# A change to a kernel

A Trainium2 kernel in Tile. Each change is traced through the code before it is run; then its result is given, and at the end why.

## The inputs

From the reference program:

~~~python
D_MODEL = 1024
BATCH = 1
SEQ = 512
DEPTH = 2
N_EVEN = (DEPTH + 1) // 2
N_ODD = DEPTH // 2
RMS_EPS = 1e-6
MLA_HEADS = 8
MLA_NOPE = 64
MLA_ROPE = 32
MLA_V = 64
Q_LORA = 384
KV_LORA = 256
ROPE_BASE = 10000.0
Q_BLOCK = 128
MLA_OUT = MLA_HEADS * MLA_V
MLA_COLS = Q_LORA + KV_LORA + MLA_ROPE
RWKV_HEAD = 64
RWKV_DIM = D_MODEL // 2
RWKV_HEADS = RWKV_DIM // RWKV_HEAD
DECAY_LORA = 64
AAA_LORA = 64
GATE_LORA = 128
RWKV_GN_EPS = RWKV_HEAD * 1e-5
RWKV_COLS = 3 * RWKV_DIM + DECAY_LORA + AAA_LORA + GATE_LORA
IN_EVEN = MLA_COLS + RWKV_COLS
MIX_EVEN = MLA_OUT + RWKV_DIM
HG_K = 128
HG_HEADS = D_MODEL // HG_K
HG_V = D_MODEL // HG_HEADS
HG_QK_DIM = HG_HEADS * HG_K
HG_V_DIM = HG_HEADS * HG_V
HG_CHUNK = 32
IN_ODD = 2 * HG_QK_DIM + 2 * HG_V_DIM
FFN_HIDDEN = -(-8 * D_MODEL // (3 * 256)) * 256
kernel_name = 'hybrid_mla_rwkv7_hgrn2_adaln'
_first_inputs = setup_inputs
~~~

The reference program's inputs, by name, type and shape:

~~~text
x: float32 [1, 512, 1024]
c: float32 [1, 1024]
positions: int32 [1, 512]
ada_w: float32 [2, 1024, 6144]
ada_b: float32 [2, 6144]
norm_mix: float32 [2, 1024]
norm_ffn: float32 [2, 1024]
w_in_even: float32 [1, 1024, 2464]
mla_q_norm: float32 [1, 384]
mla_w_uq: float32 [1, 384, 768]
mla_kv_norm: float32 [1, 256]
mla_w_ukv: float32 [1, 256, 1024]
rwkv_mu: float32 [1, 1792]
rwkv_w0: float32 [1, 512]
rwkv_w2: float32 [1, 64, 512]
rwkv_a0: float32 [1, 512]
rwkv_a2: float32 [1, 64, 512]
rwkv_g2: float32 [1, 128, 512]
rwkv_k_k: float32 [1, 512]
rwkv_k_a: float32 [1, 512]
rwkv_r_k: float32 [1, 8, 64]
rwkv_ln_w: float32 [1, 512]
rwkv_ln_b: float32 [1, 512]
w_out_even: float32 [1, 1024, 1024]
w_in_odd: float32 [1, 1024, 4096]
hg_lb_logits: float32 [2, 1024]
hg_out_norm: float32 [1, 128]
w_out_odd: float32 [1, 1024, 1024]
ffn_w_gate: float32 [2, 1024, 2816]
ffn_w_up: float32 [2, 1024, 2816]
ffn_w_down: float32 [2, 2816, 1024]
final_norm: float32 [1024]
~~~

## The kernel

This version passes the check below. Parts that the changes do not touch are left out, as marked.

~~~python
from contextlib import ExitStack
from itertools import cycle
import numpy as np
import concourse.bass as bass
import concourse.tile as tile
from concourse import mybir
F32 = mybir.dt.float32
F32R = mybir.dt.float32r
I32 = mybir.dt.int32
NX = 2
MJ, MK = 2, 1
HEAD_OUT = (1, 2, 2, 3)
ADA_A = [1, 2, 1, 0]
ADA_H = [1, 3, 2, 2, 5, 2, 1, 4]
BF16 = mybir.dt.bfloat16
U8 = mybir.dt.uint8
AF = mybir.ActivationFunctionType
ALU = mybir.AluOpType
AX = mybir.AxisListType
PSUM = bass.MemoryType.PSUM
P = 128
T = 512
D = 1024
KT = 8
NB = 4
HID = 2816
HT = 22
C_DEC = float(np.exp(-0.5))
EPS = 1e-6
SCALE = 96.0 ** -0.5
NEG = -1.0e30
TWO_PI = 6.283185307179586
PI2_A = 6.28125
MAGIC = 12582912.0
def _cut(v, bits):
    m, e = np.frexp(v)
    return float(np.ldexp(np.floor(m * 2.0 ** bits), e - bits))
PI2_B = _cut(TWO_PI - PI2_A, 11)
PI2_C = float(np.float32(TWO_PI - PI2_A - PI2_B))
INV_FREQ = np.array([
    1.0, 0.5623413324356079, 0.3162277638912201, 0.17782793939113617, 0.10000000149011612,
    0.05623412877321243, 0.03162277862429619, 0.017782794311642647, 0.009999999776482582,
    0.005623413249850273, 0.003162277862429619, 0.0017782794311642647, 0.0010000000474974513,
    0.000562341301701963, 0.0003162277862429619, 0.00017782794020604342], np.float32)
class Cols:
    def __init__(self):
        self.at, self.n = {}, 0
    def add(self, name, n):
        self.at[name] = (self.n, n)
        self.n += n
PRM = Cols()
for _n, _k in (("ada_b", 96), ("norm_mix", 16), ("norm_ffn", 16), ("final_norm", 8),
               ("q_norm", 3), ("kv_norm", 2), ("mu", 14), ("w0", 4), ("a0", 4), ("k_k", 4),
               ("k_a", 4), ("r_k", 4), ("ln_b", 4), ("ln_w", 4), ("lb", 16), ("out_norm", 1)):
    PRM.add(_n, _k)
CST = Cols()
for _n, _k in (("ident", 128), ("cent", 128), ("BB", 128), ("B2", 2)):
    CST.add(_n, _k)
MSK = Cols()
for _n, _k in (("rw", 256), ("hg", 80), ("diag", 32)):
    MSK.add(_n, _k)
def _const_arrays():
    c = np.zeros((P, CST.n), np.float32)
    m = np.zeros((P, MSK.n), np.float32)
    i = np.arange(P)
    def put(a, cols, name, v):
        o, n = cols.at[name]
        a[:, o:o + n] = v
    put(c, CST, "ident", np.eye(P))
    causal = np.where(np.arange(T)[None] <= i[:, None] + 3 * P, 0.0, NEG).astype(np.float32)
    put(c, CST, "BB", i[:, None] // 64 == i[None] // 64)
    put(c, CST, "cent", np.eye(P) - (i[:, None] // 64 == i[None] // 64) / 64.0)
    e = (i[:64, None] % 32 == i[None] % 32).astype(np.float32)
    put(c, CST, "B2", np.stack([i < 64, i >= 64], 1))
    s, t = i[:, None] % 64, i[None] % 64
    even = np.where(i[None] < 64, s <= t, s < t)
    odd = np.where(i[None] < 64, s < t, s <= t)
    put(m, MSK, "rw", np.concatenate([even, odd], 1))
    s = i[:, None]
    lv = []
    s, j = s % 32, np.arange(32)
    for b in (1, 2, 4, 8, 16):
        tr = j[(j // b) % 2 == 1][None]
        lv.append((s // b + 1 == tr // b) & ((s // b) % 2 == 0))
    put(m, MSK, "hg", np.concatenate(lv, 1))
    put(m, MSK, "diag", s == j[None])
    return c, m, e, causal
def _build(tc, I, out, dbg=None):
    nc = tc.nc
    with ExitStack() as ctx:
        _body(ctx, tc, nc, I, out, dbg or {})
def _body(ctx, tc, nc, I, out, dbg):
    V, S_, G, TE = nc.vector, nc.scalar, nc.gpsimd, nc.tensor
    cnt = [0]
    def nm(s):
        cnt[0] += 1
        return f"{s}_{cnt[0]}"
    def pools(stack, *specs, space=None):
        def make(bufs, n=T, dt=F32):
            tag = nm("p")
            kw = {"space": space} if space else {}
            pool = stack.enter_context(tc.tile_pool(name=tag, bufs=bufs, **kw))
            return lambda d=None: pool.tile([P, n], d or dt, tag=tag, name=nm("t"))
        return [make(*sp) if isinstance(sp, tuple) else make(sp) for sp in specs]
    cp = ctx.enter_context(tc.tile_pool(name="cp", bufs=1))
    WR, WH, WL = pools(ctx, (2, 1024), (2, 1024, F32R), (2, 1024, F32R))
    tp = ctx.enter_context(tc.tile_pool(name="tp", bufs=8))
    X_, = pools(ctx, 8)
    TB = {1: 4, 2: 4, 4: 8, 8: 6}
    def t_(n, dt=F32, own=""):
        return tp.tile([P, n], dt, tag=f"t{n}{own}", name=nm("t"), bufs=4 if own else TB[n])
    def dump(name, ap):
        if name in dbg:
            nc.sync.dma_start(out=dbg[name], in_=ap)
    def load(pool, name, n, dt=F32):
        t = pool.tile([P, n], dt, name="c_" + name)
        nc.sync.dma_start(out=t, in_=I[name])
        return t
    cond = cp.tile([P, D], F32, name="cond")
    nc.sync.dma_start(out=cond[0:1], in_=I["c"])
    condT = load(cp, "cT", KT)
    cst = cp.tile([P, CST.n], F32, name="cst")
    nc.sync.dma_start(out=cst[:, :P], in_=I["cst"][:, :P])
    xT = [X_() for _ in range(KT)]
    for k in range(KT):
        nc.sync.dma_start(out=xT[k], in_=I["xT"][k])
    prm = load(cp, "prm", PRM.n)
    ones, means = cp.tile([P, 1], F32, name="ones"), cp.tile([P, 2], F32, name="means")
    V.memset(ones, 1.0)
    V.memset(means[:, 0:1], 1.0 / 256)
    V.memset(means[:, 1:2], 1.0 / 384)
    msk = cp.tile([P, MSK.n], U8, name="msk")
    def pr(name, j=0, n=1):
        o, _ = PRM.at[name]
        return prm[:, o + j:o + j + n]
    def cs_(name):
        o, n = CST.at[name]
        return cst[:, o:o + n]
    def mk(name, j=0, n=None):
        o, w = MSK.at[name]
        return msk[:, o + j:o + j + (n or w)]
    ident = cs_("ident")
    blk = lambda b: slice(b * P, (b + 1) * P)
    c4 = lambda t: t.rearrange("p (c t) -> p c t", c=4)
    c8 = lambda t: t.rearrange("p (c t) -> p c t", c=8)
    def split(raw, hi, lo, n=T):
        S_.copy(hi[:, :n], raw[:, :n])
        V.tensor_tensor(out=lo[:, :n], in0=raw[:, :n], in1=hi[:, :n].bitcast(F32), op=ALU.subtract)
    wsets, wnext = [(WR, WH, WL)], [0]
    def wload(ap, n, keep=False):
        wnext[0] += 1
        R, H, L = wsets[wnext[0] % len(wsets)]
        raw = R()
        nc.sync.dma_start(out=raw[:, :n], in_=ap)
        hi, lo = H(), L()
        split(raw, hi, lo, n)
        return (hi, lo, raw) if keep else (hi, lo)
    def mm3(ps, w, offs, xs, first=True, last=True):
        n = len(offs)
        hi, lo = w
        for q, o in enumerate(offs):
            xh, xl = xs[q]
            a, b = hi[:, o:o + P], lo[:, o:o + P]
            TE.matmul(ps, a, xh, start=first and q == 0, stop=False)
            TE.matmul(ps, b, xh, start=False, stop=False)
            TE.matmul(ps, a, xl, start=False, stop=last and q == n - 1)
    OFF = [k * P for k in range(KT)]
    early = []
    def dense(PA, ap, xs):
        w = early.pop(0) if early else wload(ap, len(xs) * P)
        ps = PA()
        mm3(ps, w, OFF[:len(xs)], xs)
        return ps
    def rsqrt(src, n, mul, add, cap=None, own=""):
        v = t_(n, own=own)
        V.tensor_scalar(out=v, in0=src, scalar1=mul, scalar2=add, op0=ALU.mult, op1=ALU.add)
        y = t_(n, I32, own)
        V.tensor_scalar(out=y, in0=v.bitcast(I32), scalar1=-0.5, scalar2=float(0x5F3759DF), op0=ALU.mult, op1=ALU.add)
        y = y.bitcast(F32)
        a = t_(n, own=own)
        V.scalar_tensor_tensor(out=a, in0=y, scalar=-0.5, in1=y, op0=ALU.mult, op1=ALU.mult)
        V.tensor_tensor(out=a, in0=a, in1=v, op=ALU.mult)
        z = t_(n, own=own)
        V.scalar_tensor_tensor(out=z, in0=a, scalar=1.5, in1=y, op0=ALU.add, op1=ALU.mult)
        V.tensor_tensor(out=a, in0=z, in1=z, op=ALU.mult)
        V.tensor_tensor(out=a, in0=a, in1=v, op=ALU.mult)
        V.scalar_tensor_tensor(out=v, in0=a, scalar=-10.0 / 3.0, in1=a, op0=ALU.add, op1=ALU.mult)
        V.tensor_scalar(out=v, in0=v, scalar1=0.375, scalar2=1.875, op0=ALU.mult, op1=ALU.add)
        y = t_(n, own=own)
        V.tensor_tensor(out=y, in0=z, in1=v, op=ALU.mult)
        if cap is not None:
            V.tensor_single_scalar(out=y, in_=y, scalar=cap, op=ALU.min)
        return y
    def transpose4(ps, src):
        for b in range(NB):
            TE.transpose(ps[:, blk(b)], src[:, blk(b)], ident)
    class Stats:
        def __init__(self, n, alloc):
            self.n, self.alloc, self.acc, self.last = n, alloc, None, None
        def close(self):
            V.tensor_tensor(out=self.acc, in0=self.acc, in1=self.last, op=ALU.add)
            self.last = None
        def add(self, x):
            if self.acc is None:
                self.acc = self.last
            elif self.last is not None:
                V.tensor_tensor(out=self.acc, in0=self.acc, in1=self.last, op=ALU.add)
            self.last = self.alloc()
            S_.activation(self.last, x, AF.Square)
        def end(self, PB):
            ps = PB()
            ts = [t for t in (self.acc, self.last) if t is not None]
            for t in ts:
                for b in range(NB):
                    TE.matmul(ps[:, b:b + 1], t[:, blk(b)], ones, start=t is ts[0] and b == 0,
                              stop=t is ts[-1] and b == NB - 1)
            return rsqrt(ps[:, :NB], NB, 1.0 / self.n, EPS)
    def token_bc(y, PB):
        ps = PB()
        for b in range(NB):
            TE.matmul(ps[:, blk(b)], y[:, b:b + 1].to_broadcast([P, P]), ident, start=b == 0, stop=b == NB - 1)
        return ps
    S_.activation(cond[0:1], cond[0:1], AF.Silu)
    S_.activation(condT, condT, AF.Silu)
    half_b = cp.tile([P, 96], F32, name="half_b")
    V.tensor_single_scalar(out=half_b, in_=pr("ada_b", 0, 96), scalar=0.5, op=ALU.mult)
    mods = [cp.tile([P, 48], F32, name=f"mod{l}") for l in range(2)]
    gA = [[cp.tile([P, KT], F32, name=f"gA{l}{s}") for s in range(2)] for l in range(2)]
    def ada(l, j, alloc):
        a = t_(2, own="a")
        n, q = 0, 0
        while n < D:
            w = alloc()
            m = w.shape[1]
            nc.sync.dma_start(out=w, in_=I[f"ada{l}"][j, :, n:n + m])
            V.scalar_tensor_tensor(out=w, in0=w, scalar=1.0, in1=cond[:, n:n + m],
                                   op0=ALU.mult, op1=ALU.mult, accum_out=a[:, q:q + 1])
            n, q = n + m, q + 1
        i = 48 * l + j
        if q == 1:
            scales(l, j, a[:, 0:1], bias=pr("ada_b", i))
        else:
            scales(l, j, a, bias=half_b[:, i:i + 1], accum_out=mods[l][:, j:j + 1])
    def ada_pe(l, j, ap, w, ps):
        nc.sync.dma_start(out=w, in_=ap)
        for k in range(KT):
            TE.matmul(ps, w[:, blk(k)], condT[:, k:k + 1], start=k == 0, stop=k == KT - 1)
        scales(l, j, ps, bias=pr("ada_b", 48 * l + j))
    def scales(l, j, src, **kw):
        mod = mods[l][:, j:j + 1]
        S_.activation(mod if "accum_out" not in kw else src, src, AF.Identity, **kw)
        for s, name, o in ((0, "norm_mix", 8), (1, "norm_ffn", 32)):
            if o <= j < o + 8:
                g = pr(name, 8 * l + j - o)
                S_.activation(gA[l][s][:, j - o:j - o + 1], mod, AF.Identity, scale=g, bias=g)
    def mod_tile(l, s, k, rb, M_, H_):
        sh = 24 * s + k
        u = M_()
        V.scalar_tensor_tensor(out=u, in0=xT[k], scalar=gA[l][s][:, k:k + 1], in1=rb, op0=ALU.mult, op1=ALU.mult)
        b = mods[l][:, sh:sh + 1]
        hi, lo = H_(), H_()
        S_.activation(hi, u, AF.Identity, bias=b)
        V.scalar_tensor_tensor(out=lo, in0=u, scalar=b, in1=hi.bitcast(F32), op0=ALU.add, op1=ALU.subtract)
        return hi, lo
    def norm_h(l, s, y, M_, H_, PB):
        rb = token_bc(y, PB)
        return [mod_tile(l, s, k, rb, M_, H_) for k in range(KT)]
    def residual(ps, k, gate, stats):
        V.scalar_tensor_tensor(out=xT[k], in0=ps, scalar=gate, in1=xT[k], op0=ALU.mult, op1=ALU.add)
        if stats:
            stats.add(xT[k])
    def ahead(l, s, ap, nxt, xg, ps, bp, rb):
        hi, lo, raw = wload(ap, D, keep=True)
        for k in range(KT):
            mm3(ps, (hi, lo), [k * P], [xg[k]], first=k == 0, last=k == KT - 1)
        for k in range(KT):
            TE.matmul(bp[:, 0:1], raw[:, blk(k)], mods[l][:, 24 * s + k:24 * s + k + 1],
                      start=k == 0, stop=k == KT - 1)
        b = t_(1, own="b")
        S_.copy(b, bp[:, 0:1])
        early.extend(wload(n, D) for n in nxt)
        def end():
            w = WR()
            t, rbs = w[:, :T], w[:, T:]
            S_.copy(rbs, rb)
            V.tensor_tensor(out=t, in0=ps, in1=rbs, op=ALU.mult)
            return t, b, rbs
        return end
    def scaled(l, s, k, alloc):
        g = gA[l][s][:, k:k + 1]
        hi, lo = alloc(), alloc()
        S_.activation(hi, xT[k], AF.Copy, scale=g)
        V.scalar_tensor_tensor(out=lo, in0=xT[k], scalar=g, in1=hi.bitcast(F32), op0=ALU.mult, op1=ALU.subtract)
        return hi, lo
    def ffn(l, rb, first, extra=(), nxt=None):
        with ExitStack() as st:
            M_, A_, AD = pools(st, 8, (22, T, F32R), (2, 1024))
            PA = lambda: next(banks)()
            todo = list(extra)
            due = [0.0]
            def more(n):
                due[0] += n
                while todo and due[0] >= 1:
                    due[0] -= 1
                    ada(*todo.pop(0), AD)
            hs = [mod_tile(l, 1, k, rb, M_, H_) for k in range(KT)]
            first = first()
            stats = Stats(D, M_)
            nh = HT // 2
            xg = []
            for half in range(2):
                acts = []
                for j in range(half * nh, half * nh + nh):
                    sg = M_()
                    if j == 0:
                        S_.activation(sg, first[0], AF.Silu, bias=first[1])
                    else:
                        S_.activation(sg, dense(PA, I[f"fg{l}"][j], hs), AF.Silu)
                    V.tensor_tensor(out=sg, in0=dense(PA, I[f"fu{l}"][j], hs), in1=sg, op=ALU.mult)
                    hi, lo = A_(), A_()
                    split(sg, hi, lo)
                    acts.append((hi, lo))
                    more(MJ)
                for k in range(KT):
                    ps = PA()
                    o = half * nh * P
                    mm3(ps, wload(I[f"fd{l}"][k, :, o:o + 6 * P], 6 * P), OFF[:6], acts[:6], last=False)
                    mm3(ps, wload(I[f"fd{l}"][k, :, o + 6 * P:o + nh * P], 5 * P), OFF[:5], acts[6:], first=False)
                    residual(ps, k, mods[l][:, 40 + k:41 + k], half and stats)
                    if half and nxt is not None:
                        xg.append(scaled(l + 1, 0, k, H_))
                    more(MK)
            rb = token_bc(stats.end(PB), PB)
            return rb, ahead(l + 1, 0, nxt[0], nxt[1:], xg, PA(), PB(), rb) if nxt is not None else None
    later = iter(range(16, 40))
    def gates(n, alloc):
        for _ in range(n):
            ada(0, next(later), alloc)
    with ExitStack() as l0:
        AB, RP, M_ = pools(l0, (1, 8 * 1024), 21, 20)
        HR = lambda: M_(F32R)
        lp = l0.enter_context(tc.tile_pool(name="lp", bufs=1))
        yh = [None] * KT
        pairs = [None] * 4
        e_all = lp.tile([P, 32], F32, name="e_all")
        bv = [lp.tile([P, T], F32, name=f"bv{p}") for p in range(4)]
        causal = lp.tile([P, T], BF16, name="causal")
        trig = lp.tile([P, T], F32, name="trig")
        onesr = M_()[0:1, :P]
        V.memset(onesr, 1.0)
        with ExitStack() as st:
            PC, = pools(st, 2, space=PSUM)
            for q in range(2):
                ps, cq = PC(), cond[:, q * T:(q + 1) * T]
                TE.matmul(ps, onesr, cq[0:1], start=True, stop=True)
                (V.tensor_copy if q else S_.copy)(cq, ps)
            n = NB * 16
            w, full = M_(), M_()
            pos, freq = full[:, :NB].bitcast(I32), w[:, 2 * n:2 * n + 16]
            nc.sync.dma_start(out=pos, in_=I["pos"])
            nc.sync.dma_start(out=freq, in_=I["freq"])
            posf = t_(4)
            V.tensor_copy(posf, pos)
            ang, turns = w[:, :n], w[:, n:2 * n]
            V.tensor_tensor(out=ang.rearrange("p (b f) -> p b f", b=NB), in0=posf.unsqueeze(2).to_broadcast([P, NB, 16]),
                            in1=freq.unsqueeze(1).to_broadcast([P, NB, 16]), op=ALU.mult)
            def reduce(turn, consts):
                V.tensor_scalar(out=turns, in0=ang, scalar1=1.0 / turn, scalar2=MAGIC, op0=ALU.mult, op1=ALU.add)
                V.tensor_scalar(out=turns, in0=turns, scalar1=-MAGIC, scalar2=None, op0=ALU.add)
                for c in consts:
                    V.scalar_tensor_tensor(out=ang, in0=turns, scalar=-c, in1=ang, op0=ALU.mult, op1=ALU.add)
            reduce(TWO_PI * 4096.0, [c * 4096.0 for c in (PI2_A, PI2_B, PI2_C)])
            reduce(TWO_PI, (PI2_A, PI2_B, PI2_C))
            small = ang.rearrange("p (b f) -> p b f", b=NB)
            ang, turns = full[:, :4 * n], full[:, 4 * n:]
            big = ang.rearrange("p (b s f) -> p b s f", b=NB, s=4)
            V.tensor_scalar(out=big[:, :, 0:2], in0=small.unsqueeze(2).to_broadcast([P, NB, 2, 16]),
                            scalar1=float(np.float32(np.pi / 2)), scalar2=None, op0=ALU.add)
            V.tensor_scalar(out=big[:, :, 2], in0=small, scalar1=-1.0, scalar2=None, op0=ALU.mult)
            V.tensor_copy(big[:, :, 3], small)
            reduce(TWO_PI, (TWO_PI,))
            V.tensor_scalar(out=ang, in0=ang, scalar1=3.1415925, scalar2=-3.1415925, op0=ALU.min, op1=ALU.max)
            sin = M_()
            S_.activation(sin.rearrange("p (b w s) -> p b w s", b=NB, w=2),
                          ang.rearrange("p (b s) -> p b s", b=NB).unsqueeze(2).to_broadcast([P, NB, 2, 64]), AF.Sin)
            ps = PC()
            transpose4(ps, sin)
            S_.copy(trig, ps)
            dump("trig", trig)
        A_all = AB()
        A5 = A_all.rearrange("p (e g w q f) -> p e g w q f", e=2, g=4, w=2, q=4)
        A4 = [A5[:, :, c // 2, c % 2] for c in range(8)]
        chunk = lambda t, c: t[c // 4][:, (c // 2 % 2) * 256 + (c % 2) * P:(c // 2 % 2) * 256 + (c % 2) * P + P]
        SCA, = pools(l0, (1, 1024))
        with ExitStack() as ph:
            RT, = pools(ph, 9)
            pp = ph.enter_context(tc.tile_pool(name="pp", bufs=1))
            omu = pp.tile([P, 14], F32, name="omu")
            V.tensor_scalar(out=omu, in0=pr("mu", 0, 14), scalar1=-1.0, scalar2=1.0, op0=ALU.mult, op1=ALU.add)
            oka = pp.tile([P, 4], F32, name="oka")
            V.tensor_scalar(out=oka, in0=pr("k_a", 0, 4), scalar1=-1.0, scalar2=1.0, op0=ALU.mult, op1=ALU.add)
            rst = pp.tile([P, T], F32, name="rst")
            G.memset(rst, 1.0)
            G.memset(c8(rst)[:, :, 0:1], 0.0)
            def shifted(j, ps, alloc):
                o = alloc()
                S_.activation(o, ps, AF.Copy, scale=omu[:, j:j + 1])
                V.scalar_tensor_tensor(out=o[:, 1:], in0=ps[:, :T - 1], scalar=pr("mu", j), in1=o[:, 1:],
                                       op0=ALU.mult, op1=ALU.add)
                return o
            hs = []
            with ExitStack() as st:
                PA, PP = pools(st, 6, 2, space=PSUM)
                ss, cols = PP(), PP()
                for k in range(KT):
                    sq = M_()
                    S_.activation(sq, xT[k], AF.Square)
                    for b in range(NB):
                        TE.matmul(ss[:, b:b + 1], sq[:, blk(b)], ones, start=k == 0 and b == 0,
                                  stop=k == KT - 1 and b == NB - 1)
                rb = token_bc(rsqrt(ss[:, :NB], NB, 1.0 / D, EPS), PP)
                ps6 = [PA() for _ in range(6)]
                for k in range(KT):
                    for j in (8 + k, k):
                        if k < 2:
                            i = 2 * k + (j < 8)
                            ada_pe(0, j, I["ada0p"][i], A_all[:, 1024 * i:1024 * i + 1024], cols[:, i:i + 1])
                        else:
                            ada(0, j, RP)
                    hs.append(mod_tile(0, 0, k, rb, M_, HR))
                    w = wload(I["win0a"][k], 768)
                    for j in range(6):
                        mm3(ps6[j], w, [j * P], [hs[k]], first=k == 0, last=k == KT - 1)
                pre = {j: shifted(j, ps6[j], RT if j == 0 else RP if j in (1, 4) else X_) for j in (5, 4, 0, 2, 3, 1)}
            G.memset(A_all, 0.0)
            PS, PT, PO = pools(l0, 2, 1, 1, space=PSUM)
            PP, PA1, PA2 = pools(ph, 1, 1, 2, space=PSUM)
            banks = cycle((PA2, PA2, PA1))
            PA = lambda: next(banks)()
            nc.sync.dma_start(out=cst[:, P:], in_=I["cst"][:, P:])
            g2 = load(lp, "g2", T)
            w = RT()
            nc.sync.dma_start(out=w, in_=I["causal"])
            V.tensor_copy(causal, w)
            w2a2 = load(pp, "w2a2", T)
            for o in range(0, MSK.n, T):
                n = min(T, MSK.n - o)
                w = RT()
                nc.sync.dma_start(out=w[:, :n], in_=I["msk"][:, o:o + n])
                V.tensor_copy(msk[:, o:o + n], w[:, :n])
            def rw_prep(p, d, wa):
                k, r, v = d["k"], d["r"], d["v"]
                zw = PT()
                TE.matmul(zw, w2a2[0:64, blk(p)], wa[0:64], start=True, stop=True)
                sw = RT()
                S_.activation(sw, zw, AF.Sigmoid, bias=pr("w0", p))
                za = PO()
                TE.matmul(za, w2a2[64:128, blk(p)], wa[64:128], start=True, stop=True)
                a = RT()
                S_.activation(a, za, AF.Sigmoid, bias=pr("a0", p))
                cs = RT()
                S_.activation(cs, k, AF.Square, scale=pr("k_k", p))
                ss = PP()
                for b in range(NB):
                    TE.matmul(ss[:, 2 * b:2 * b + 2], cs[:, blk(b)], cs_("B2"), start=b == 0, stop=b == NB - 1)
                ri = rsqrt(ss[:, :8], 8, 1.0, 0.0, cap=1e12)
                V.tensor_copy(c8(cs), ri.unsqueeze(2).to_broadcast([P, 8, 64]))
                yield
                rb = PP()
                transpose4(rb, cs)
                kk = RT()
                V.scalar_tensor_tensor(out=kk, in0=k, scalar=pr("k_k", p), in1=rb, op0=ALU.mult, op1=ALU.mult)
                pi = RT()
                V.tensor_tensor_scan(pi, rst, sw, 0.0, ALU.mult, ALU.add)
                mid = t_(8)
                V.tensor_copy(mid.unsqueeze(2), c8(pi)[:, :, 31:32])
                V.tensor_tensor(out=c8(pi), in0=c8(pi), in1=mid.unsqueeze(2).to_broadcast([P, 8, 64]),
                                op=ALU.subtract)
                pw = sw
                S_.activation(pw, pi, AF.Exp, scale=-C_DEC)
                S_.activation(pi, pi, AF.Exp, scale=C_DEC)
                pm, pn = t_(8), t_(8)
                S_.activation(pm, mid, AF.Exp, scale=C_DEC)
                S_.activation(pn, mid, AF.Exp, scale=-C_DEC)
                V.tensor_tensor(out=e_all[:, 8 * p:8 * p + 7].unsqueeze(2), in0=c8(pw)[:, 0:7, 63:64],
                                in1=pn[:, 1:8].unsqueeze(2), op=ALU.mult)
                k2 = cs
                S_.activation(k2, a, AF.Identity, scale=pr("k_a", p), bias=oka[:, p:p + 1])
                V.tensor_tensor(out=k2, in0=k2, in1=k, op=ALU.mult)
                rk = k
                V.scalar_tensor_tensor(out=rk, in0=r, scalar=pr("r_k", p), in1=k2, op0=ALU.mult, op1=ALU.mult)
                yield
                bp = PP()
                TE.matmul(bp, cs_("BB"), rk, start=True, stop=True)
                V.tensor_tensor(out=bv[p], in0=bp, in1=v, op=ALU.mult)
                S_.activation(bv[p], bv[p], AF.Identity, bias=pr("ln_b", p))
                ar, bk = [RP(), RP()], [RP(), RP()]
                g2v = lambda t, q: t[:, 256 * q:256 * q + 256].rearrange("p (g t) -> p g t", g=2)
                g4v = lambda t, q: t[:, 256 * q:256 * q + 256].rearrange("p (g w t) -> p g w t", g=2, w=2)
                inner = lambda t: t.rearrange("p (g x) -> p g x", g=2)[:, :, 64:192]
                inner4 = lambda t: t.rearrange("p (g w t) -> p g w t", g=2, w=4)[:, :, 1:3, :]
                outer = lambda t: t.rearrange("p (g w t) -> p g w t", g=2, w=4)[:, :, 0:4:3, :]
                for q in range(2):
                    V.tensor_tensor(out=inner(ar[q])[:, :, 1:], in0=g2v(kk, q)[:, :, 1:],
                                    in1=g2v(pw, q)[:, :, :P - 1], op=ALU.mult)
                    V.tensor_tensor(out=inner4(ar[q])[:, :, :, 0:1], in0=g4v(kk, q)[:, :, :, 0:1],
                                    in1=pm[:, 4 * q:4 * q + 4].rearrange("p (g w) -> p g w", g=2).unsqueeze(3),
                                    op=ALU.mult)
                    V.tensor_tensor(out=outer(ar[q]), in0=g4v(r, q), in1=g4v(pw, q), op=ALU.mult)
                V.scalar_tensor_tensor(out=kk, in0=kk, scalar=-1.0, in1=a, op0=ALU.mult, op1=ALU.mult)
                for q in range(2):
                    V.tensor_tensor(out=inner(bk[q]), in0=g2v(kk, q), in1=g2v(pi, q), op=ALU.mult)
                    V.tensor_tensor(out=outer(bk[q]), in0=g4v(k2, q), in1=g4v(pi, q), op=ALU.mult)
                pairs[p] = dict(ar=ar, bk=bk, v=v)
            sc = SCA()
            sc5 = sc.rearrange("p (j g h) -> p g h j", j=32, g=4)
            def a_mats(p):
                for hp in range(2):
                    rows = slice(64 * hp, 64 * hp + 64)
                    for w in range(2):
                        ps = (PT, PO)[w]()
                        for g in range(4):
                            c = 2 * g + w
                            TE.matmul(ps[:, blk(g)], chunk(pairs[p]["bk"], c)[rows], chunk(pairs[p]["ar"], c)[rows],
                                      start=g == 0, stop=g == 3)
                        dst = A5[:, hp, :, w, p]
                        V.copy_predicated(dst, mk("rw", P * w, P).unsqueeze(1).to_broadcast([P, 4, P]), c4(ps))
                        o = 64 - 64 * w
                        for b in range(2):
                            rr = slice(o + 32 * b, o + 32 * b + 32)
                            S_.copy(sc5[rr, :, 4 * hp + p], dst[rr, :, o + 32 * b:o + 32 * b + 32])
            proj = lambda j, alloc: pre[j] if j < 6 else shifted(j, dense(PA, I["win0"][j - 6], hs), alloc)
            wa = proj(0, RT)
            S_.activation(wa[0:64], wa[0:64], AF.Tanh)
            todo = iter(())
            for p in range(4):
                d = {}
                d["k"] = proj(2 + 3 * p, X_)
                next(todo, None)
                d["r"] = proj(3 + 3 * p, X_)
                for _ in todo:
                    pass
                if p:
                    a_mats(p - 1)
                d["v"] = proj(4 + 3 * p, RP)
                if p == 0:
                    sg = proj(1, RP)
                    S_.activation(sg, sg, AF.Sigmoid)
                todo = rw_prep(p, d, wa)
                next(todo)
                gates(ADA_A[p], RP)
            for _ in todo:
                pass
            a_mats(3)
        with ExitStack() as ph:
            RM, = pools(ph, 4)
            Rm = []
            with ExitStack() as st:
                SC, GS = pools(st, (2, 1024), (2, 256))
                tmp_, = pools(st, (2, 1024))
                PG, = pools(st, 2, space=PSUM)
# ... lines 562 to 565 left out
                def at(t, row, col, *dims):
                    return bass.AP(tensor=t.tensor, offset=t.offset + 32 * row + col,
                                   ap=[list(t.ap[0])] + [list(d) for d in dims])
# ... lines 569 to 620 left out
            with ExitStack() as st:
                XS, YS, YN, UV, BN, SN = pools(st, 1, 2, 1, 3, 2, (2, 256))
                PX, PU, PT_ = pools(st, 2, 1, 1, space=PSUM)
# ... lines 624 to 629 left out
                def natural(g):
                    ps = PT_()
                    for p in range(4):
                        TE.matmul(ps[:, blk(p)], pairs[p]["v"][:, blk(g)], cs_("cent"), start=p == 0, stop=p == 3)
                    ev, od = UV(), UV()
                    S_.copy(ev[0:64], ps[0:64])
                    S_.copy(od[64:128], ps[64:128])
                    G.memset(ev[64:128], 0.0)
                    G.memset(od[0:64], 0.0)
                    return ev, od
# ... lines 640 to 680 left out
                def finish(c, uv, xy, yo, ys):
                    yrow = slice(yo, yo + 64)
                    for h in range(8):
                        TE.matmul(xy[yrow, h64(h)], A4[c][:, h % 2, h // 2, yrow], uv[:, h64(h)],
                                  start=c == 0 and h == 0, stop=h == 7, tile_position=(0, yo))
                    S_.copy(ys[yrow], xy[yrow])
                def group_norm(g, ys):
# ... lines 688 to 697 left out
                    for p in range(4):
                        V.scalar_tensor_tensor(out=yf[:, blk(p)], in0=ps[:, blk(p)], scalar=pr("ln_w", p),
                                               in1=bv[p][:, blk(g)], op0=ALU.mult, op1=ALU.add)
                    ps = PT_()
# ... lines 702 to 709 left out
                def keys(c):
                    ps = PT_()
                    for p in range(4):
                        TE.transpose(ps[:, blk(p)], chunk(pairs[p]["bk"], c), ident)
                    bn = BN()
                    S_.copy(bn, ps)
                    return bn
# ... lines 717 to 735 left out
        for j in range(5):
            ps = dense(PS, I["winl"][j], hs)
            gain = pr("kv_norm", j) if j < 2 else pr("q_norm", j - 2)
            hi, lo = (HR(), HR()) if j < 2 else (X_(F32R), X_(F32R))
            S_.activation(hi, ps, AF.Copy, scale=gain)
# ... lines 741 to 749 left out
        ps = dense(PS, I["winl"][5], hs)
        kr = M_()
        S_.copy(kr[0:64], ps[0:64])
        rkq = lp.tile([P, 12], F32, name="rkq")
        rs = rsqrt(sums[:, :8], 8, 1.0, EPS, own="l")
        V.tensor_copy(rkq[:, :8], rs)
        V.tensor_single_scalar(out=rkq[:, 8:12], in_=rs[:, 4:8], scalar=-SCALE, op=ALU.mult)
        V.tensor_tensor(out=kr[0:64], in0=kr[0:64], in1=trig[0:64], op=ALU.mult)
        kr4, em = PS(), M_()
        nc.sync.dma_start(out=em[0:64, :P], in_=I["E"])
        TE.matmul(kr4, em[0:64, :P], kr[0:64], start=True, stop=True)
        kT = [M_(), M_()]
        for q in range(2):
            rope = slice(64, 128) if q == 0 else slice(0, 64)
            S_.copy(kT[q][rope], kr4[rope])
        wv = wload(I["wv"], 1024)
        vn = [M_() for _ in range(NB)]
        for b in range(NB):
            ps = PS()
# ... lines 769 to 773 left out
            S_.activation(vn[b], ps, AF.Copy, scale=rkq[:, b:b + 1])
        rbk = M_()
        V.tensor_copy(c4(rbk), rkq[:, 0:4].unsqueeze(2).to_broadcast([P, NB, P]))
        ps = PO()
# ... lines 778 to 782 left out
        def scores(h, i):
# ... lines 784 to 792 left out
            if i == 0:
                qps = PS()
                mm3(qps, mla["w"], [par * 384 + k * P for k in range(3)], cq)
                qt = M_()
                S_.copy(qt[nope], qps[nope])
                V.tensor_tensor(out=qt[rope], in0=qps[rope], in1=trig[rope], op=ALU.mult)
# ... lines 799 to 803 left out
            V.tensor_tensor_reduce(out=sps[:, :nk], in0=sps[:, :nk], in1=causal[:, 3 * P - i * P:], scale=rkq[:, 8 + i:9 + i],
                                   scalar=3.0e38, op0=ALU.add, op1=ALU.min, accum_out=mn)
            pt = M_()
            S_.activation(pt[:, :nk], sps[:, :nk], AF.Exp, bias=mn, scale=-1.0,
                          accum_out=mla["sum", h][:, i:i + 1])
            return pt
        def values(h, i, pt):
# ... lines 811 to 815 left out
            for j in range(i + 1):
                TE.transpose(tps[:, blk(j)], pt[:, blk(j)], ident)
            pT = M_()
            S_.copy(pT[:, :nk], tps[:, :nk])
            for j in range(i + 1):
# ... lines 821 to 837 left out
        PR, = pools(l0, 4, space=PSUM)
        xs = []
        def out_rwkv(n):
            for _ in range(n):
                k = len(xs)
                x = RP()
                nc.sync.dma_start(out=x, in_=I["xT"][k])
                ps = dense(PR, I["wo0"][k, :, T:], yh[4:])
                V.scalar_tensor_tensor(out=x, in0=ps, scalar=mods[0][:, 16 + k:17 + k], in1=x,
                                       op0=ALU.mult, op1=ALU.add)
                xs.append(x)
        before = None
# ... lines 850 to 860 left out
        xg = []
        for k in range(KT):
            ps = dense((PS, PR)[k % 2], I["wo0"][k, :, :T], yh[:4])
            xT[k] = X_()
            V.scalar_tensor_tensor(out=xT[k], in0=ps, scalar=mods[0][:, 16 + k:17 + k], in1=xs[k],
                                   op0=ALU.mult, op1=ALU.add)
            stats.add(xT[k])
            xg.append(scaled(0, 1, k, HR if k < 6 else lambda: RP(F32R)))
        rb = token_bc(stats.end(PO), PO)
        first = ahead(0, 1, I["fg0"][0], [], xg, PR(), PT(), rb)()
    for k in range(KT):
        dump(f"x1_{k}", xT[k])
    wsets.append(pools(ctx, (2, 1024), (2, 1024, F32R), (2, 1024, F32R)))
    H_, = pools(ctx, (16, T, F32R))
    PA, PB, PC, PD = pools(ctx, 3, 2, 2, 1, space=PSUM)
# ... lines 876 to 878 left out
    with ExitStack() as l1:
        M_, R_, C_, Z_, N_, D_, O_ = pools(l1, 8, 10, 8, (4, 256), (2, P), (2, P), (16, T, F32R))
        lp = l1.enter_context(tc.tile_pool(name="lp1", bufs=1))
        lb, olb = lp.tile([P, 8], F32, name="lb"), lp.tile([P, 8], F32, name="olb")
        l0_, l1_ = pr("lb", 0, 8), pr("lb", 8, 8)
        mx, e0, e1 = t_(8), t_(8), t_(8)
        V.tensor_tensor(out=mx, in0=l0_, in1=l1_, op=ALU.max)
        V.tensor_tensor(out=e0, in0=l0_, in1=mx, op=ALU.subtract)
        V.tensor_tensor(out=e1, in0=l1_, in1=mx, op=ALU.subtract)
        S_.activation(e0, e0, AF.Exp)
        S_.activation(e1, e1, AF.Exp)
        V.tensor_tensor(out=mx, in0=e0, in1=e1, op=ALU.add)
        V.reciprocal(mx, mx)
        V.tensor_tensor(out=e0, in0=e0, in1=mx, op=ALU.mult)
        V.tensor_tensor(out=e1, in0=e1, in1=mx, op=ALU.mult)
        V.tensor_tensor(out=e1, in0=e0, in1=e1, op=ALU.add)
        V.tensor_tensor(out=lb, in0=e1, in1=e0, op=ALU.subtract)
        V.tensor_scalar(out=olb, in0=lb, scalar1=-1.0, scalar2=1.0, op0=ALU.mult, op1=ALU.add)
        hs = [mod_tile(1, 0, k, rb, M_, H_) for k in range(KT)]
        oh = []
        first = first()
# ... lines 900 to 917 left out
        def hg_mix(h, f, kk, q, vt, gt):
# ... lines 919 to 972 left out
            S = None
            for c in range(NB):
# ... lines 975 to 978 left out
                if c < NB - 1:
# ... lines 980 to 987 left out
                    S = n
# ... lines 989 to 995 left out
            transpose4(ps, sq)
            V.scalar_tensor_tensor(out=gt, in0=ps, scalar=pr("out_norm"), in1=gt, op0=ALU.mult, op1=ALU.mult)
            hi, lo = O_(), O_()
            split(gt, hi, lo)
# ... lines 1000 to 1003 left out
        xg = []
        for k in range(KT):
            residual(dense((PA, PA, PA, PB)[k % 4], I["wo1"][k], oh), k, mods[1][:, 16 + k:17 + k], stats)
            xg.append(scaled(1, 1, k, H_))
        rb = token_bc(stats.end(PB), PB)
        first = ahead(1, 1, I["fg1"][0], [I["fu1"][0], I["fg1"][1], I["fu1"][1]][:NX], xg, PA(), PB(), rb)
    for k in range(KT):
        dump(f"x3_{k}", xT[k])
    rb, _ = ffn(1, rb, first)
    with ExitStack() as st:
        M_, = pools(st, 12)
        for k in range(KT):
            o = M_()
            V.scalar_tensor_tensor(out=o, in0=xT[k], scalar=pr("final_norm", k), in1=rb, op0=ALU.mult, op1=ALU.mult)
            nc.sync.dma_start(out=out[k], in_=o)
def _tiles(w, cols=None):
    k, n = w.shape
    return w.reshape(k // P, P, n // P, P).transpose(2, 1, 0, 3).reshape(n // P, P, k)
def _layout(x, c, positions, ada_w, ada_b, norm_mix, norm_ffn, w_in_even, mla_q_norm, mla_w_uq, mla_kv_norm,
            mla_w_ukv, rwkv_mu, rwkv_w0, rwkv_w2, rwkv_a0, rwkv_a2, rwkv_g2, rwkv_k_k, rwkv_k_a, rwkv_r_k,
            rwkv_ln_w, rwkv_ln_b, w_out_even, w_in_odd, hg_lb_logits, hg_out_norm, w_out_odd, ffn_w_gate,
            ffn_w_up, ffn_w_down, final_norm):
    a = {}
    a["xT"] = x[0].T.reshape(KT, P, T)
    col = lambda v: v.reshape(-1, P).T
    w = w_in_even[0]
# ... lines 1030 to 1036 left out
    mu = rwkv_mu[0][order - rw]
    a["win0a"] = w[:, order[:768]].reshape(KT, P, 768)
    a["win0"] = _tiles(w[:, order[768:]])
    wk = w[:, 640:672]
# ... lines 1041 to 1057 left out
    for l in range(2):
# ... lines 1059 to 1061 left out
        a[f"ada{l}"] = ada_w[l].T.reshape(48, P, D)
    cols = dict(ada_b=col(ada_b), norm_mix=col(norm_mix), norm_ffn=col(norm_ffn),
                final_norm=col(final_norm), q_norm=col(mla_q_norm), kv_norm=col(mla_kv_norm), mu=col(mu),
                w0=col(rwkv_w0), a0=col(rwkv_a0), k_k=col(rwkv_k_k), k_a=col(rwkv_k_a), r_k=col(rwkv_r_k),
                ln_b=col(rwkv_ln_b), ln_w=col(rwkv_ln_w), lb=col(hg_lb_logits), out_norm=col(hg_out_norm))
    a["prm"] = np.concatenate([cols[n] for n in PRM.at], 1)
    a["c"], a["cT"] = c, c.reshape(KT, P).T
    a["ada0p"] = _tiles(ada_w[0])[[8, 0, 9, 1]]
    a["freq"] = np.broadcast_to(INV_FREQ, (P, 16))
    a["pos"] = positions[0].astype(np.int32).reshape(NB, P).T
    a["cst"], a["msk"], a["E"], a["causal"] = _const_arrays()
    return {k: np.ascontiguousarray(v) for k, v in a.items()}
def kernel(**inputs):
# ... lines 1075 to 1078 left out
    I = {k: nc.dram_tensor(f"in_{k}", v.shape, mybir.dt.from_np(v.dtype), kind="ExternalInput").ap()
         for k, v in arrays.items()}
    out = nc.dram_tensor("out_0", (KT, P, T), F32, kind="ExternalOutput").ap()
    with tile.TileContext(nc) as tc:
        _build(tc, I, out)
    r = run_bass_kernel_spmd(nc, [{f"in_{k}": v for k, v in arrays.items()}], core_ids=[0])
# ... lines 1085 to 1087 left out
~~~

## The check

Each version is built for the chip and then run in the instruction-level simulator with its race detector on. The run must end, and the outputs must be finite and agree with the reference within bounds. A version can fail by a data race, a semaphore race, a deadlock, NaN or inf, wrong values, a read of memory that it has not written, or a refusal by the build. The simulator fills memory that was never written with NaN and refuses most reads of bytes that still belong to an earlier tile. Tile gives a tile its slot at its first write; tiles of one tag take their slots in the order in which the code first writes them, while other ready work may be reordered; a deadlock over slots is found when the kernel is built.

## Change 1, to the kernel above

~~~diff
--- before.py
+++ after.py
@@ -122,9 +122,7 @@
     cst = cp.tile([P, CST.n], F32, name="cst")
     nc.sync.dma_start(out=cst[:, :P], in_=I["cst"][:, :P])
     xT = [X_() for _ in range(KT)]
-    for k in range(KT):
-        nc.sync.dma_start(out=xT[k], in_=I["xT"][k])
-    prm = load(cp, "prm", PRM.n)
+    prm = cp.tile([P, PRM.n], F32, name="prm")
     ones, means = cp.tile([P, 1], F32, name="ones"), cp.tile([P, 2], F32, name="means")
     V.memset(ones, 1.0)
     V.memset(means[:, 0:1], 1.0 / 256)
@@ -223,7 +221,6 @@
     S_.activation(cond[0:1], cond[0:1], AF.Silu)
     S_.activation(condT, condT, AF.Silu)
     half_b = cp.tile([P, 96], F32, name="half_b")
-    V.tensor_single_scalar(out=half_b, in_=pr("ada_b", 0, 96), scalar=0.5, op=ALU.mult)
     mods = [cp.tile([P, 48], F32, name=f"mod{l}") for l in range(2)]
     gA = [[cp.tile([P, KT], F32, name=f"gA{l}{s}") for s in range(2)] for l in range(2)]
     def ada(l, j, alloc):
@@ -346,6 +343,16 @@
         bv = [lp.tile([P, T], F32, name=f"bv{p}") for p in range(4)]
         causal = lp.tile([P, T], BF16, name="causal")
         trig = lp.tile([P, T], F32, name="trig")
+        n = NB * 16
+        w, full = M_(), M_()
+        pos, freq = full[:, :NB].bitcast(I32), w[:, 2 * n:2 * n + 16]
+        nc.sync.dma_start(out=pos, in_=I["pos"])
+        nc.sync.dma_start(out=freq, in_=I["freq"])
+        for k in range(KT):
+            nc.sync.dma_start(out=xT[k], in_=I["xT"][k])
+            if k == 3:
+                nc.sync.dma_start(out=prm, in_=I["prm"])
+                V.tensor_single_scalar(out=half_b, in_=pr("ada_b", 0, 96), scalar=0.5, op=ALU.mult)
         onesr = M_()[0:1, :P]
         V.memset(onesr, 1.0)
         with ExitStack() as st:
@@ -354,11 +361,6 @@
                 ps, cq = PC(), cond[:, q * T:(q + 1) * T]
                 TE.matmul(ps, onesr, cq[0:1], start=True, stop=True)
                 (V.tensor_copy if q else S_.copy)(cq, ps)
-            n = NB * 16
-            w, full = M_(), M_()
-            pos, freq = full[:, :NB].bitcast(I32), w[:, 2 * n:2 * n + 16]
-            nc.sync.dma_start(out=pos, in_=I["pos"])
-            nc.sync.dma_start(out=freq, in_=I["freq"])
             posf = t_(4)
             V.tensor_copy(posf, pos)
             ang, turns = w[:, :n], w[:, n:2 * n]
~~~

### Trace

**Step 1. The hunks.**
- Hunk 1 drops the eight loads into `xT[k]` and replaces `prm = load(cp, "prm", PRM.n)` by a bare `cp.tile([P, PRM.n], F32, name="prm")`. It touches the `X_` tag (8 slots), the `cp` pool and the sync DMA queue.
- Hunk 2 drops the `V.tensor_single_scalar` that fills `half_b` (`cp`, [128, 96]).
- Hunk 3 adds, inside `l0` after `trig`, `n`, `w`, `full`, `pos`, `freq` with their two DMAs, then the eight `xT` loads, with the `prm` load and the `half_b` operation at `k == 3`. It touches the `M_` tag (20 slots), `X_`, `prm` and `half_b`.
- Hunk 4 drops the old copies of the `n`, `w`, `full`, `pos`, `freq` lines from the `PC` block.

**Step 2. Is `prm` read before its new load?**
The closure `pr` returns `prm[:, o + j:o + j + n]`, and `prm` is bound before `pr` is defined. The statements executed between the old load point and the new one are: the memsets of `ones` and `means`, the tile calls for `msk`, `half_b`, `mods` and `gA`, the two `Silu` activations on `cond` and `condT`, the opening of the `l0` pools, and the `lp` tile calls. The rest is function and class definitions. None of them calls `pr`.

The first call now is `pr("ada_b", 0, 96)`, written directly below `nc.sync.dma_start(out=prm, in_=I["prm"])`. `ada_b` is the first entry of `PRM`, so this is columns 0 to 95, all inside the load. Later calls, such as `omu` from `pr("mu", 0, 14)`, come after `ph` opens. Every read follows the write in code, so the tracked dependency is an ordinary read after write.

**Step 3. Does the bare tile match the one `load` made?**
`load` did `pool.tile([P, n], dt, name="c_" + name)` with F32, so the shape and dtype are equal. The width is 96+16+16+8+3+2+14+28+16+1 = 200 columns, 800 bytes. Only the name changes, from `c_prm` to `prm`.

A clash of names would make two tiles share the single `cp` slot. The printed `cp` names are `cond`, `c_cT`, `cst`, `ones`, `means`, `msk`, `half_b`, `mod0`, `mod1` and `gA00` to `gA11`. `prm` is not among them. The DRAM input is called `in_prm`. The growth of space is zero.

**Step 4. Is `half_b` read before its fill?**
It is read only in `ada`, at `bias=half_b[:, i:i + 1]` in the branch where `q` is not 1. The first printed `ada` call is `ada(0, j, RP)` at `k` = 2 in the `ph` block, well below the new fill. The operands are SBUF F32 on the Vector engine, as before. The two neighbours on that engine are the memset of `means` before and the memset of `onesr` after; neither shares bytes with it.

The fill can hold the Vector queue until the `prm` DMA lands. That DMA needs a free `cp` slot and its place in the sync queue, and nothing on the Vector engine stands before it. It costs time at most.

**Step 5. Can `cp` give slots this late?**
`prm` and `half_b` are now first written after the `l0` pools are open. `msk` is also a `cp` tile and gets its first write inside `ph` (`V.tensor_copy(msk[:, o:o + n], w[:, :n])`); `mod0` and `gA00` are first written by `scales` there too. Each tag of `cp` has its own slot, so no tile has to be released first.

**Step 6. The `xT` loads by hand.**
`xT = [X_() for _ in range(KT)]` still makes eight tiles of one tag with eight slots. First writes run k = 0, 1, 2, 3, then `prm` and `half_b`, then k = 4 to 7. No other `X_` tile is written before them: the first later ones are the shifted projections in `pre`, after the squares and `mod_tile` calls have used `xT`. `prm` is in another pool, so it cannot disturb the order of the tag.

The first read of `xT[0]` is `S_.activation(sq, xT[k], AF.Square)` inside `ph`, after all eight loads. In the last trip, k = 7 loads `xT[7]` and nothing is skipped: the condition on `k` adds work and does not replace any.

**Step 7. The `M_` slots.**
Old first-write order: `onesr`, `full`, `w`, `sin`. New order: `full` (by `pos`), `w` (by `freq`), `onesr`, `sin`. That is four tiles at 20 slots, so all start without waiting. The following `sq` tiles, the `u` tiles and the sixteen `hs` halves take freed slots.

Does a release circle back? `onesr` ends with the two `PC` matmuls. `w` ends when `small` has been copied into `big`; `full` ends when `sin` is produced; `sin` ends with `transpose4`. All these come before the `ph` work in code and need no later `M_` tile. After sixteen `hs` tiles four slots remain, and the short-lived `u` tiles pass through them as before.

**Step 8. Do the names survive the move?**
Between the new definitions and their use come the `xT` loop, which binds `k`, the `onesr` memset, and the `q` loop, which binds `q`, `ps`, `cq`. None rebinds `n`, `w`, `full`, `pos` or `freq`. `pr` has its own parameter `n`.

So `n` is 64: `ang` is columns 0 to 63 of `w`, `turns` 64 to 127, `freq` 128 to 143. No overlap exists. `pos` is columns 0 to 3 of `full`, read by `V.tensor_copy(posf, pos)` before `big` overwrites columns 0 to 255 of `full`; that write after read is within one tile and is tracked.

**Step 9. DMA completion and engine order.**
Sync issue order becomes `cond`, `cT`, `cst`, `pos`, `freq`, `xT0` to `xT3`, `prm`, `xT4` to `xT7`. The Trainium skill's DMA page states that completion on one issuing queue is not FIFO and that only the full semaphore count shows that data landed. Could a reader rely on queue position? The code contains no hand-made waits here; each consumer names the tile it reads, and Tile generates the wait from that access. The removed lines took no explicit wait with them either.

No destination of one moved DMA overlaps another's: eight separate `X_` slots, one `cp` slot, two `M_` slots.

**Step 10. PSUM and the `PC` block.**
The `PC` pool still has two slots, used by the `q` matmuls and then by the transpose. The moved lines contain no PSUM operand. `onesr` is memset before the first matmul, and `cq[0:1]` has been through `Silu`.

**Step 11. Weighing.**
The left-out lines lie elsewhere and in later phases; no printed read is displaced ahead of its write. The arithmetic is unchanged, so values should agree. The riskiest new access is the `half_b` read of `prm` within the loop at `k == 3`; the `dma_start` into `prm` on the line above closes it. The forecast is that the version will build, run and agree.

Verdict before the run: it passes the check (chance of passing: 96 in 100).

### Result

The version passed the check.

## Why change 1 passed

A near version read memory that it had not written, or went out of bounds:

~~~text
RuntimeError: Attempt to read data for sbuf tensor prm_87 (id: 17) accessed memory that's uninitialized
~~~

From that version to this one:

~~~diff
--- before.py
+++ after.py
@@ -222,5 +222,4 @@
     S_.activation(condT, condT, AF.Silu)
     half_b = cp.tile([P, 96], F32, name="half_b")
-    V.tensor_single_scalar(out=half_b, in_=pr("ada_b", 0, 96), scalar=0.5, op=ALU.mult)
     mods = [cp.tile([P, 48], F32, name=f"mod{l}") for l in range(2)]
     gA = [[cp.tile([P, KT], F32, name=f"gA{l}{s}") for s in range(2)] for l in range(2)]
@@ -354,4 +353,5 @@
             if k == 3:
                 nc.sync.dma_start(out=prm, in_=I["prm"])
+                V.tensor_single_scalar(out=half_b, in_=pr("ada_b", 0, 96), scalar=0.5, op=ALU.mult)
         onesr = M_()[0:1, :P]
         V.memset(onesr, 1.0)
~~~

The easiest place to break was the new distance between `prm`'s allocation and its load. Hunk 1 leaves `prm = cp.tile([P, PRM.n], F32, name="prm")` with no write, and the load now stands inside `l0`, at `k == 3`. Any use of `pr(...)` traced before that line reads bytes that nothing has written.

The one such reader was `V.tensor_single_scalar(out=half_b, in_=pr("ada_b", 0, 96), ...)`, which stood just after `half_b` is allocated. Hunk 2 removes it there, and hunk 3 puts it directly under `nc.sync.dma_start(out=prm, in_=I["prm"])`. Tile then sees a write followed by a read and makes the read wait.

The near version differs in those two lines only: it keeps the `half_b` fill at its old place. Its message, uninitialized data in `prm_87`, names the tile that this fill reads. Tile takes dependencies from the order in which accesses are written, so a later load cannot hold back an earlier read. The rule comes from Tile's tracking of accesses in code order and from the check's refusal of a read of memory that the version has not written; the message confirms it. In the kernel before the change, `load(cp, "prm", PRM.n)` stood above the fill and protected it.

The trace in hindsight. The forecast was right. Step 2 decided it, with step 4: no `pr` call runs between the bare tile and the load, and the `half_b` fill follows the load. The near version's message confirms that this was the live risk.

Step 2's list is short: the `pos` and `freq` loads and the loads of `xT[0]` to `xT[3]` also stand before the new `prm` load, and none of them calls `pr`. Both orders of first writes in step 7 match the DMA and memset lines; its remark that the following tiles take freed slots is loose, since four tiles leave sixteen of the twenty slots unused. The 200 columns of step 3 also recount: 96+16+16+8+3+2+14+28+16+1.

The pass settles the slot doubts of steps 5 to 7 for the build, and nothing about the chip. Steps 3 and 4 covered only printed `cp` names and printed `ada` calls, and step 11 took the left-out lines to lie elsewhere.

To carry over. When a load is moved later and its tile is left bare at the old place, list every reader of that tile, closures such as `pr` included, that the code reaches before the new load; each must move below it, since Tile orders a read only after writes that stand before it.
